# A change to a kernel

A Trainium2 kernel in raw Bass. Each change is traced through the code before it is run; then its result is given, and at the end why.

## The inputs

From the reference program:

~~~python
D_MODEL = 2048
BATCH = 1
SEQ = 512
DEPTH = 1
DEC_BATCH = 8
DEC_SEQ = 8
PAST_LEN = 4096
PAGE_SIZE = 128
D_MIX = D_MODEL
D_CONV = D_MIX // 2
CONV_W = 3
ML_HEADS = 4
ML_DV = (D_MIX // 2) // ML_HEADS
ML_DK = ML_DV // 2
ML_CHUNK = 64
D_FF = ((8 * D_MODEL + 3 * 256 - 1) // (3 * 256)) * 256
EPS = 1e-6
_SPLITS = (D_CONV, D_CONV, D_CONV,
           ML_HEADS * ML_DK, ML_HEADS * ML_DK, ML_HEADS * ML_DV, ML_HEADS * ML_DV,
           ML_HEADS, ML_HEADS)
N_IN = sum(_SPLITS)
_SPLIT_IDX = [sum(_SPLITS[: i + 1]) for i in range(len(_SPLITS) - 1)]
kernel_name = "hybrid_shortconv_mlstm_step"
_drawn_inputs = setup_inputs
def setup_inputs(seed: int = 0) -> dict:
    key = jax.random.key(seed)
    ks = jax.random.split(key, 24)
    nrm = jax.random.normal
    f32 = jnp.float32
    return {
        "x_prompt": nrm(ks[0], (BATCH, SEQ, D_MODEL), f32),
        "x_sample": nrm(ks[1], (DEC_BATCH, DEC_SEQ, D_MODEL), f32),
        "state_conv": nrm(ks[2], (DEPTH, DEC_BATCH, CONV_W - 1, D_CONV), f32),
        "state_mlstm_C": 0.3 * nrm(ks[3], (DEPTH, DEC_BATCH, ML_HEADS, ML_DK, ML_DV), f32),
        "state_mlstm_n": 0.5 * nrm(ks[4], (DEPTH, DEC_BATCH, ML_HEADS, ML_DK), f32),
        "state_mlstm_m": 0.5 * nrm(ks[5], (DEPTH, DEC_BATCH, ML_HEADS), f32),
        "norm1_g": 1.0 + 0.02 * nrm(ks[6], (DEPTH, D_MODEL), f32),
        "w_in": nrm(ks[7], (DEPTH, D_MODEL, N_IN), f32) * D_MODEL ** -0.5,
        "b_igate": -2.0 + 0.1 * nrm(ks[8], (DEPTH, ML_HEADS), f32),
        "b_fgate": jnp.linspace(3.0, 6.0, ML_HEADS, dtype=f32)[None] + 0.1 * nrm(ks[9], (DEPTH, ML_HEADS), f32),
        "conv_w": nrm(ks[10], (DEPTH, CONV_W, D_CONV), f32) * CONV_W ** -0.5,
        "conv_out_g": 1.0 + 0.02 * nrm(ks[11], (DEPTH, D_CONV), f32),
        "mlstm_out_g": 1.0 + 0.02 * nrm(ks[12], (DEPTH, ML_HEADS * ML_DV), f32),
        "w_out": nrm(ks[13], (DEPTH, D_MIX, D_MODEL), f32) * D_MIX ** -0.5,
        "norm2_g": 1.0 + 0.02 * nrm(ks[14], (DEPTH, D_MODEL), f32),
        "w_ffn_gate": nrm(ks[15], (DEPTH, D_MODEL, D_FF), f32) * D_MODEL ** -0.5,
        "w_ffn_up": nrm(ks[16], (DEPTH, D_MODEL, D_FF), f32) * D_MODEL ** -0.5,
        "w_ffn_down": nrm(ks[17], (DEPTH, D_FF, D_MODEL), f32) * D_FF ** -0.5,
        "final_norm_g": 1.0 + 0.02 * nrm(ks[18], (D_MODEL,), f32),
    }
def setup_inputs(seed=0):
    import zlib
    import numpy as np
    out = dict(_drawn_inputs(seed))
    spreads = {}
    factors = {'conv_out_g': 4.746, 'mlstm_out_g': 8.0, 'norm2_g': 4.59, 'final_norm_g': 2.839}
    for name, (base, spread) in spreads.items():
        noise = np.random.default_rng([zlib.crc32(name.encode()), seed]).standard_normal(out[name].shape)
        drawn = base * np.exp(spread * noise) if base else spread * noise
        out[name] = __import__('jax').numpy.asarray(drawn.astype(out[name].dtype))
    for name, factor in factors.items():
        out[name] = (out[name] * factor).astype(out[name].dtype)
    return out
~~~

## The kernel

This version passes the check below. Parts that the changes do not touch are left out, as marked.

~~~python
from contextlib import ExitStack
import concourse.bass as bass
from concourse import mybir
P = 128
ALU = mybir.AluOpType
ACT = mybir.ActivationFunctionType
F32 = mybir.dt.float32
F32R = mybir.dt.float32r
EPS = 1e-6
XTW = 96
BLK_A, BLK_B = 4, 6
ds = bass.ds
class Chain:
    def __init__(self, eng, sem):
        self.eng, self.sem, self.n, self.terms = eng, sem, 0, []
# ... lines 16 to 20 left out
    def link(self, ins):
        ins.then_inc(self.sem, 1)
        self.n += 1
        self.eng.wait_ge(self.sem, self.value())
# ... lines 25 to 27 left out
    def leave(self, start, times, what):
        _, per = self.terms.pop()
        assert self.n - start == per, f"{what}: {self.n - start} links in a round"
        self.n = start + per * times
def hybrid_trunk_step(nc, x_prompt, x_sample, state_conv, state_C, state_n, state_m, norm1_g, w_in,
# ... lines 33 to 35 left out
    TP, D = x_prompt.shape[1], x_prompt.shape[2]
    NB, TS = x_sample.shape[0], x_sample.shape[1]
    T = TP + NB * TS
    HT = T // 2
    KT = D // P
    H, DK, DV = state_C.shape[2:]
    CW, DC = conv_w.shape[1:]
    NG = DC // P
# ... lines 44 to 46 left out
    CH = P
    NC = TP // CH
    SW = T - TP
    XT = T // XTW
    assert T % (2 * XTW) == 0 and DK == P and DV == 2 * P and GH == 2
    assert DC == KT * P // 2 and H * DV == DC and SW == 64 and NC * CH == TP and CW == 3
# ... lines 53 to 59 left out
    V_G1 = V_N + NB * H
    assert V_G1 + KT <= P
    TILES_H = 6 + 3 * GH
    I_OUT = 1 + H * TILES_H
    I_FFN = I_OUT + KT
# ... lines 65 to 76 stand in the diff
    GM = FT // GU
    DK4, DN = 4, 512
    NBD = D // DN
    KC = 2 * DK4
    FS = 2 * KT
    NCH, PPC = FS // KT, KT // 2
# ... lines 83 to 85 left out
    assert FT == GU * GM + 2 and FT - FS == NCD * KC + DK4 and NCD == 1
    BANK_A = (2, 3, 0)
    DOWN_BANK = (2, 3, 1, 4, 0, 5, 6, 7)
    with ExitStack() as ctx:
        sem = lambda name: ctx.enter_context(nc.semaphore(name))
# ... lines 91 to 114 left out
        ss_col = keep("ss_col", [P, XT])
        rstd_col = keep("rstd_col", [P, XT])
        X0 = used[0]
        xhi = keep("xhi", [P, 2 * KT, HT], F32R)
        xlo = keep("xlo", [P, 2 * KT, HT], F32R)
# ... lines 120 to 126 left out
        def region(start):
            pos = [R0 + start]
            def take(name, shape, dt=F32):
                t = at(name, shape, dt, pos[0])
                pos[0] += nbytes(shape)
                assert base + pos[0] <= nc.sbuf_usable_end, (name, base + pos[0])
                return t
            take.pos = pos
            return take
        take = region(0)
        xtok = take("xtok", [XTW, XT, D])
        vrows = take("vrows", [V_G1, P])
        g1_rows = take("g1_rows", [KT, P])
        srows = take("srows", [2 * NB, DC])
# ... lines 141 to 147 stand in the diff
        gate = take("gate", [XTW, XT, 2 * H])
        col = {n: take("col_" + n, [XTW, XT, H]) for n in ("ax", "e", "u", "d", "z", "ln", "rec", "lf")}
        take = region(0)
        row = {n: take("row_" + n, [H, T]) for n in ("li", "lf", "mask", "b", "m", "pre", "l")}
        mprev = take("mprev", [H, NC + NB])
        rows = take("rows", [P, T])
        assert take.pos[0] <= R0 + XB
        take = region(0)
# ... lines 156 to 158 left out
        take = region(XB)
# ... lines 160 to 176 left out
        assert base + R0 + 2 * XB <= nc.sbuf_usable_end
# ... lines 178 to 193 left out
        take = region(cg_at)
# ... lines 195 to 207 left out
        ophi = [at(f"ophi{j}", [P, GK, HT], F32R, a) for j, (a, _) in enumerate(op_at)]
        oplo = [at(f"oplo{j}", [P, GK, HT], F32R, b) for j, (_, b) in enumerate(op_at)]
        opraw = [at(f"opraw{j}", [P, GK, HT], F32, b) for j, (_, b) in enumerate(op_at)]
# ... lines 211 to 226 left out
        cacc = [at(f"cacc{j}", [P, 2, 2, HT], F32, a) for j, a in enumerate((W0 + 10 * OPB, TOP + 11648))]
        assert W0 + 10 * OPB + 4608 <= TOP
        x1t = [at("x1t0", [P, 5, P], F32, TOP + 32384), at("x1t1", [P, 5, P], F32, 2048)]
        HU_AT = (W0, W0 + 18432, W0 + 53248, W0 + 71680)
        hhi = [at(f"hhi{j}", [P, DK4, TP], F32R, a) for j, a in enumerate(HU_AT)]
        hlo = [at(f"hlo{j}", [P, DK4, TP], F32R, a + 8192) for j, a in enumerate(HU_AT)]
        hraw = [at(f"hraw{j}", [P, DK4, TP], F32, a + 8192) for j, a in enumerate(HU_AT)]
        hs = [at(f"hs{j}", [P, DK4, 2, SW], F32R, a + 16384) for j, a in enumerate(HU_AT)]
        hsraw = [at(f"hsraw{j}", [P, DK4, 2, SW], F32, a + 16384) for j, a in enumerate(HU_AT)]
        DW_AT = (X0 + 45056, W0 + 36864, X0, W0 + 71680)
        dwhi = [at(f"dwhi{j}", [P, DK4, DN], F32R, a) for j, a in enumerate(DW_AT)]
        dwlo = [at(f"dwlo{j}", [P, DK4, DN], F32R, a + 8192) for j, a in enumerate(DW_AT)]
        draw = [at(f"draw{j}", [P, DK4, DN], F32, a) for j, a in enumerate((X0 + 28672, X0 + 36864, X0 + 16384))]
# ... lines 240 to 247 left out
        x1_t = nc.dram_tensor("x1_t", [KT, P, T], F32, kind="Internal").ap()
        opr = nc.dram_tensor("opr", [5, P, GK, HT], F32, kind="Internal").ap()
        h_t = nc.dram_tensor("h_t", [FT - FS, P, T], F32, kind="Internal").ap()
        hop = nc.dram_tensor("hop", [7, P, FS // 2, HT], F32, kind="Internal").ap()
        cpart = nc.dram_tensor("cpart", [KT, P, T], F32, kind="Internal").ap()
        x1_tok = nc.dram_tensor("x1_tok", [T, D], F32, kind="Internal").ap()
        ps = ctx.enter_context(nc.psum_tensor("ps", [P, 8, 512], F32))
        ps_flat = ps.rearrange("p a b -> p (a b)")
        pair = lambda i: ps[:, 2 * (i % 2):2 * (i % 2) + 2, 0:HT]
        side = lambda bank, n=T: ps_flat[:, bank * 512:bank * 512 + n]
        side_halves = lambda bank: ps[:, bank:bank + 2, 0:HT]
        conv_pair = lambda i: side_halves(BLK_A + 2 * (i % 2))
        raw_in = [sem("raw_in0"), sem("raw_in1")]
        gained = sem("gained")
        halves_free = sem("halves_free")
# ... lines 263 to 274 stand in the diff
                             "m_ok", "pre_ok", "l_ok", "rows_hi_ok", "rows_lo_ok", "l_t"))
        sel_ok, bc_mm, bc_read = (sem(n) for n in ("sel_ok", "bc_mm", "bc_read"))
        w_exp, w_masked, pool_chain = sem("w_exp"), sem("w_masked"), sem("pool_chain")
        k_s_mm, kt_ok, p_ok, v0_t, v0_ok, v1_t, v1_ok = (
            sem(n) for n in ("k_s_mm", "kt_ok", "p_ok", "v0_t", "v0_ok", "v1_t", "v1_ok"))
        den_ok = sem("den_ok")
        u_mm, state_ok, num_mm, h_ok, us_mm, cs_ok, hsq_ok, hsum_ok, hs_mm, rh_in, rh_ok = (
            sem(n) for n in ("u_mm", "state_ok", "num_mm", "h_ok", "us_mm", "cs_ok", "hsq_ok", "hsum_ok",
                             "hs_mm", "rh_in", "rh_ok"))
        so_ok, ysq_ok, cs_in, c_out = (
            sem(n) for n in ("so_ok", "ysq_ok", "cs_in", "c_out"))
        ssc_ok, ssc_mm, rc_in, rc_ok, mix_heads, mix_hi, mix_lo = (
            sem(n) for n in ("ssc_ok", "ssc_mm", "rc_in", "rc_ok", "mix_heads", "mix_hi", "mix_lo"))
        tails_ok, tail_mm, rows_out = sem("tails_ok"), sem("tail_mm"), sem("rows_out")
        x1_ok, ss2_ok, ss2_mm, r2_in, r2_ok = (
            sem(n) for n in ("x1_ok", "ss2_ok", "ss2_mm", "r2_in", "r2_ok"))
        xsp_st, xres_in, x1_st, xg_ok, t_step, tsum_st, b11_hi, b11_lo, t1_hi, t1_lo = (
            sem(n) for n in ("xsp_st", "xres_in", "x1_st", "xg_ok", "t_step", "tsum_st", "b11_hi", "b11_lo",
                             "t1_hi", "t1_lo"))
        op_hi, op_lo = sem("op_hi"), sem("op_lo")
        g_raw = [sem(f"g_raw{j}") for j in range(6)]
        g_hi, g_lo, g_used, sum_ok = (sem(n) for n in ("g_hi", "g_lo", "g_used", "sum_ok"))
        p1c_ok, p5c_ok, u2c_ok, c11_ok, c22_ok, c12_ok, gz_ok, s_ok, sg_ok, c21_ok, hf_st = (
            sem(n) for n in ("p1c_ok", "p5c_ok", "u2c_ok", "c11_ok", "c22_ok", "c12_ok", "gz_ok", "s_ok",
                             "sg_ok", "c21_ok", "hf_st"))
        xtr_mm, x1t_ok = sem("xtr_mm"), sem("x1t_ok")
        x1t_st = [sem("x1t_st0"), sem("x1t_st1")]
        c_in = [sem(f"c_in{j}") for j in range(2)]
        d_in = [sem(f"d_in{j}") for j in range(3)]
        h_in = [sem(f"h_in{j}") for j in range(3)]
        d_hi, d_lo, d_used, dh_hi, dh_lo, d_bank, d_read = (
            sem(n) for n in ("d_hi", "d_lo", "d_used", "dh_hi", "dh_lo", "d_bank", "d_read"))
        gain_ok, y_half, gfb_in, sq_ok, rf_in, rf_ok, y_ok = (
            sem(n) for n in ("gain_ok", "y_half", "gfb_in", "sq_ok", "rf_in", "rf_ok", "y_ok"))
        acc_in = [sem(f"acc_in{b}") for b in range(NBD)]
        dve_chain, out_done, small_out = sem("dve_chain"), sem("out_done"), sem("small_out")
# ... lines 311 to 315 left out
        def _(sp):
            def load(i, w_k, col, k_halves, first=False):
                for half, (k0, n) in enumerate(k_halves):
                    if not first:
                        sp.wait_ge(lo_done, 4 * (i - 2) + 2 * half + 2)
                        sp.sem_inc(halves_free, 1)
                    sp.dma_start(wraw[:, half, 0:n, :], w_k[:, ds(k0, n), ds(col, P)]).then_inc(raw_in[half], 16)
            full = ((0, 8), (8, 8))
            mix_order = ((MIX_K[0], 8), (MIX_K[8], 8))
# ... lines 325 to 336 stand in the diff
                        h * DV + COL_O, h * DV + (COL_O + P)]
                for g in range(GH):
                    cols += [h * (GH * P) + (c + g * P) for c in (COL_C, COL_X, COL_B)]
                for j, col in enumerate(cols):
                    load(i + j, w_in_k, col, full, first=first and j == 0)
                    if first and j == 0:
                        small_inputs()
            def small_inputs():
                def small(dst, src):
                    sp.dma_start(dst, src).then_inc(small_in, 16)
# ... lines 347 to 354 left out
                small(bias_c[:, 0:H], b_igate.to_broadcast([XTW, H]))
                small(bias_c[:, H:2 * H], b_fgate.to_broadcast([XTW, H]))
# ... lines 357 to 363 left out
            G_SRC = ((w_gate_k, 0), (w_up_k, 0), (w_up_k, GK), (w_gate_k, GK))
            def group_load(m, u, i):
                w_k, k0 = G_SRC[i]
                col = m * (GU * P) + u * P
                slot = (4 * u + i) % 6
                sp.dma_start(graw(slot), w_k[:, k0:k0 + GK, ds(col, P)]).then_inc(g_raw[slot], 16)
# ... lines 370 to 381 left out
            def block_load(d, i):
                k0 = d // PPC * KT + (0, 0, 1, 1)[i]
                col = (2 * (d % PPC) + (0, 1, 1, 0)[i]) * P
                slot = (4 * (FT + d) + i) % 6
                sp.dma_start(graw(slot), w_down_k[:, k0:k0 + KT - 1:2, col:col + P]).then_inc(g_raw[slot], 16)
# ... lines 387 to 397 left out
            def hidden_load(c, j):
                sp.wait_ge(g_used, 7 * (FT + c * PPC - 1) + j + 1)
                done = (d_in[j] if j < 2 else tok_in[j - 2])
                sp.dma_start(opraw[j][:], hop[HOP_ROW[j], :, c * GK:(c + 1) * GK, :]).then_inc(done, 16)
            def sum_load(d):
# ... lines 403 to 412 left out
                src = (x1_t if d < PPC else cpart)[j:j + 2]
                sp.dma_start(cacc[d % 2].rearrange("p n a t -> p n (a t)"), src.rearrange("k p t -> p k t")).then_inc(c_in[d % 2], 16)
            sp.wait_ge(w_used, 4 * I_OUT)
            sp.wait_ge(xsp_st, 16 * KT)
            group_loads(0, 0, first=True)
            sp.wait_ge(w_used, 4 * I_FFN)
            sp.wait_ge(tsum_st, 80 * (GK - 1))
            for j in range(5):
                sp.dma_start(opraw[j + 2][:, 0:GK - 1, :], opr[j][:, 0:GK - 1, :]).then_inc(tok_in[j], 16)
# ... lines 422 to 454 left out
            def down_load(n):
# ... lines 456 to 458 left out
                k0 = FS + c * KC + half * DK4
                sp.dma_start(draw[n % 3][:], w_down_k[:, k0:k0 + DK4, b * DN:(b + 1) * DN]).then_inc(d_in[n % 3], 16)
            def h_load(j):
                src = h_t[j * DK4:(j + 1) * DK4].rearrange("k p t -> p k t")
                sp.dma_start(hraw[j % 4][:], src[:, :, 0:TP]).then_inc(h_in[j], 16)
                sp.dma_start(hsraw[j % 4][:, :, 1, :], src[:, :, TP:T]).then_inc(h_in[j], 16)
# ... lines 465 to 486 left out
            for n, t in enumerate((0, 4, 1, 2, 3)):
# ... lines 488 to 496 left out
        def _(pe):
            halves = (0, 1)
            def gemm(i, hi, lo, ks, sizes, parts, ready=None, between={}):
# ... lines 500 to 502 left out
                for q, size in enumerate(sizes):
                    pe.wait_ge(lo_done, 4 * (i - 1) + q + 1)
                    for s in range(size):
# ... lines 506 to 509 left out
                        k, (out, first, last) = ks[n], where[n]
                        for moving in (hi, lo):
                            for a in halves:
                                pe.matmul(out[:, a, :], whi[:, q, s, :], moving[:, 2 * k + a, :],
                                          start=first and moving is hi, stop=False)
                        for a in halves:
                            mm = pe.matmul(out[:, a, :], wlo[:, q, s, :], hi[:, 2 * k + a, :],
                                           start=False, stop=last)
                        n += 1
                    mm.then_inc(w_used, 1)
            one = lambda out, lhsT, rhs, start=True, stop=True: pe.matmul(out, lhsT, rhs, start=start, stop=stop)
            def idle_work(n, bank=7):
                for _ in range(n):
                    pe.transpose(ps[:, bank, 0:P], ident[:], ident[:])
            pe.wait_ge(const_ok, 2)
            idle_work(IDLE_FIRST)
# ... lines 526 to 558 stand in the diff
                for t in range(XT):
                    mm = pe.transpose(ps[0:XTW, BLK_A, t * 4 * H:(t + 1) * 4 * H], zgf[:, t * XTW:(t + 1) * XTW],
                                      ident[0:4 * H, 0:4 * H])
                mm.then_inc(zg_t, 1)
                pe.wait_ge(small_in, 16 * SMALLS)
                pe.transpose(ps[:, BLK_A + 1, 0:V_G1], vrows[:], ident[0:V_G1, 0:V_G1])
# ... lines 565 to 568 left out
            def spread_rstd():
                pe.wait_ge(diag_ok, 1)
                for t in range(XT):
                    mm = one(ps[:, BLK_B + t // 3, (t % 3) * XTW:(t % 3 + 1) * XTW], ones[0:XTW, :], diag[:, t, :])
                mm.then_inc(rb_mm, 1)
            def gates_by_head():
                pe.wait_ge(lf_c_ok, 1)
                pe.wait_ge(rstd_ok, 1)
                for src, c0, bank in ((gate, 0, BLK_A), (col["lf"], 0, BLK_B)):
                    for t in range(XT):
                        mm = pe.transpose(ps[0:H, bank + t // 3, (t % 3) * XTW:(t % 3 + 1) * XTW],
                                          src[:, t, c0:c0 + H], ident[0:XTW, 0:XTW])
# ... lines 581 to 589 left out
            def head_tile(h, j, between={}):
                i = h * TILES_H + 1 + j
                gemm(i, xhi, xlo, heads, K_FULL, [(KT, pair(1 + j))], between=between)
# ... lines 593 to 595 left out
            def round_of_head(h, last):
# ... lines 597 to 611 left out
                for c in range(NC + 1):
                    n = CH if c < NC else SW
                    tok = slice(c * CH, c * CH + n)
# ... lines 615 to 621 left out
                def v_by_token(bank, src, done):
# ... lines 623 to 673 left out
                if not last:
# ... lines 675 to 707 left out
            def product(m, u, p, bank, start, ks=(0, GK)):
                slot = (7 * u + p) % 3
                pe.wait_ge(g_lo, m * (7 * GU) + (7 * u + p + 1))
                out = ps[:, bank, 0:HT]
# ... lines 712 to 715 left out
                              skip_group_check=True)
                    mm = pe.matmul(out, gw_ring[:, slot, 1, k, :], ophi[p][:, k, :], start=False, stop=k == GK - 1,
                                   skip_group_check=True)
                if ks[1] == GK:
                    mm.then_inc(g_used, 1)
# ... lines 721 to 727 stand in the diff
                mm.then_inc(g_used, 1)
            def turn_pair(d):
                pe.wait_ge(c21_ok, FT + d + 1)
                if d > PPC:
                    pe.wait_ge(x1t_ok, 2 * (d - PPC))
# ... lines 733 to 757 left out
            def first_group():
# ... lines 759 to 767 left out
                for p, bank, start, ready in ((2, bank_a, False, p1c_ok), (3, bank_b, True, None),
# ... lines 769 to 773 left out
                    product(0, 0, p, bank, start, (0, 4))
                    pe.wait_ge(op_lo, 3 * (p - 2) + 3)
                    product(0, 0, p, bank, start, (4, GK))
                    if p == 2:
                        norm_squares()
            def down_group(d):
# ... lines 780 to 782 left out
                for p, bank, start, ready, n in ((0, bank_a, True, c21_ok, g - 2), (1, bank_c, True, c12_ok, g),
# ... lines 784 to 787 left out
                    if d % PPC == 0:
                        whole_product(m, u, p, bank, start, d // PPC)
                    else:
                        if d % PPC == 1:
                            pe.wait_ge(op_lo, 15 + 14 * (d // PPC) + 2 * p + 2)
                        product(m, u, p, bank, start)
# ... lines 794 to 802 left out
            def down_block(x, n, j, t, start, stop):
                out = ps[:, DOWN_BANK[x % 8], :]
                s, w = j % 4, (n % 3 if n < NU - 1 else 3)
                for k in range(DK4):
                    if t < 4:
                        tok = slice(t * P, (t + 1) * P)
# ... lines 809 to 860 left out
        def _(act):
            def hi(i, q, sizes=K_FULL, gain=None):
                s0, n = sum(sizes[2 * (q // 2):q]), sizes[q]
                if gain is None:
                    act.wait_ge(raw_in[q // 2], i * 16)
                else:
                    act.wait_ge(gained, gain)
                act.wait_ge(w_used, 4 * (i - 1) + q + 1)
                act.activation(whi[:, q, 0:n, :], wraw[:, q // 2, s0:s0 + n, :], ACT.Copy).then_inc(hi_done, 1)
            act.dma_start(g1_rows[:], norm1_g.rearrange("l (k p) -> (l k) p", p=P)).then_inc(g1_in, 16)
# ... lines 871 to 896 stand in the diff
            act.activation(rstd_col[0:XTW, :], ss_col[0:XTW, :], ACT.Sqrt).then_inc(rstd_c_ok, 1)
            hi(2, 0, gain=5)
            act.wait_ge(ax_ok, 1)
            act.activation(col["e"][:], col["ax"][:], ACT.Exp, scale=-1.0).then_inc(e_ok, 1)
            act.wait_ge(u_ok, 1)
            act.activation(col["ln"][:], col["u"][:], ACT.Ln).then_inc(ln_ok, 1)
            hi(2, 1, gain=6)
            act.wait_ge(m_ok, 1)
            act.activation(rows[64:64 + H, :], row["m"][:], ACT.Exp, scale=-1.0).then_inc(rows_ok, 1)
            hi(2, 2, gain=7)
            hi(2, 3, gain=8)
# ... lines 908 to 910 left out
            hi(3, 0, gain=9)
            act.activation(rows_hi[:], rows[:], ACT.Copy).then_inc(rows_hi_ok, 1)
            hi(3, 1, gain=10)
            hi(3, 2, gain=11)
# ... lines 915 to 919 left out
            hi(3, 3, gain=12)
            def mix_high(n):
                k = MIX_K[n]
                act.activation(mixhi[:, 2 * k:2 * k + 2, :], mixf[:, 2 * k:2 * k + 2, :],
                               ACT.Copy).then_inc(mix_hi, 1)
            def round_of_head(h, last):
                i = h * TILES_H + 1
                hv = h + 1
                def quarter(j, q):
                    n = i + (j + 1)
                    if last and j == TILES_H - 1:
                        out_hi(0, q)
                    else:
                        hi(n, q, gain=4 * (n - 1) + q + 1)
# ... lines 934 to 958 left out
                act.activation(kf[:], h0[:], ACT.Square)
                act.activation(qf[:], h1[:], ACT.Square).then_inc(hsq_ok, 1)
# ... lines 961 to 966 left out
                act.activation(sqy[:], mixf[:, ds(h * 4, 2), :], ACT.Square).then_inc(ysq_ok, 1)
# ... lines 968 to 997 left out
                act.activation(sqy[:], mixf[:, ds(h * 4 + 2, 2), :], ACT.Square).then_inc(ysq_ok, 1)
# ... lines 999 to 1021 left out
            def pair_done(m):
                act.wait_ge(t_step, m * 4 + 4)
                act.activation(ophi[1][:, ds(m, 1), :], tsum[:, 3:4, :], ACT.Copy).then_inc(t1_hi, 1)
# ... lines 1025 to 1030 left out
            def out_tile(m, p, nxt, before=None, follow=None, last=False):
# ... lines 1032 to 1043 left out
                if p == 0:
                    act.wait_ge(xg_ok, n + 1)
                    act.activation(ophi[0][:, ds(m, 1), :], xg[:, 0, 0:1, :], ACT.Copy).then_inc(b11_hi, 1)
                if last:
                    act.wait_ge(t_step, m * 4 + 1)
                    act.activation(ophi[1][:, m:m + 1, :], tsum[:, 3:4, :], ACT.Copy).then_inc(t1_hi, 1)
                act.activation(sq2[:], x1[:], ACT.Square).then_inc(sq_ok, 1)
# ... lines 1051 to 1074 left out
            def product_hi(m, u, p, early=False):
# ... lines 1076 to 1081 left out
                act.activation(gw_ring[:, (7 * u + p) % 3, 0], source(u, p), ACT.Copy).then_inc(g_hi, 1)
            def whole_copy(m, u, p):
                if p in SUM_OF:
                    act.wait_ge(sum_ok, m * (4 * GU) + (4 * u + SUM_OF[p]))
                else:
                    raw_ready(m, u, RAW_OF[p])
                act.wait_ge(g_used, m * (7 * GU) + (7 * u + p - 2))
                act.activation(gw_whole[:, (7 * u + p) % 3, 0], source(u, p), ACT.Copy).then_inc(g_hi, 1)
            last_pair = (tsum[:, 0:1, :], xg[:, 1, 0:1, :], tsum[:, 1:2, :], xg[:, 1, 1:2, :], tsum[:, 2:3, :])
# ... lines 1091 to 1097 stand in the diff
                g = m * GU + u
                act.wait_ge(g_used, m * (7 * GU) + (7 * u + p + 1))
                if not (isinstance(g, int) and g == 0):
                    act.wait_ge(read_ok, g)
                act.activation(to[:], ps[:, bank, 0:HT], ACT.Copy).then_inc(done, 1)
# ... lines 1103 to 1117 left out
            def group(m, u, first=False, root=False, last=False):
# ... lines 1119 to 1134 left out
                product_hi(m, u, 5)
                if last:
                    hidden_hi(0, 0)
                product_hi(m, u, 6)
                if last:
# ... lines 1140 to 1146 stand in the diff
                act.wait_ge(c21_ok, FT + d + 1)
                j = 2 * (d % PPC)
                act.dma_start(cpart[j:j + 2].rearrange("k p t -> p k t"), cacc[d % 2].rearrange("p n a t -> p n (a t)")).then_inc(tsum_st if d % 2 else x1_st, 16)
            def turned_out(d):
                for n in range(2):
# ... lines 1152 to 1155 left out
                    act.activation(x1t[n][:, 0:4, :], ps[:, 5 + 2 * n, :].rearrange("p (t c) -> p t c", c=P), ACT.Copy)
                    act.activation(x1t[n][0:SW, 4, :], ps[0:SW, 6, n * P:(n + 1) * P], ACT.Copy).then_inc(x1t_ok, 1)
                for n in range(2):
                    i = 2 * (d - PPC) + n
                    act.wait_ge(x1t_ok, i + 1)
                    col = slice(i * P, (i + 1) * P)
# ... lines 1162 to 1205 left out
            out_tile(KT // 2 - 1, 1, begin, last=True)
            act.wait_ge(t_step, 4 * GK)
            act.wait_ge(w_used, 4 * I_FFN)
# ... lines 1209 to 1231 left out
            for g in range(FS // GU * GU, FT):
                group(g // GU, g % GU, last=g == FT - 1)
            for d in range(NCH * PPC):
                down_group(d)
            def down_hi(n):
                act.wait_ge(d_in[n % 3], 16 * (n // 3 + 1) + (16 * NCH if n % 3 < 2 else 0))
# ... lines 1238 to 1241 left out
                act.activation(dwhi[n % 3 if n < NU - 1 else 3][:], draw[n % 3][:], ACT.Copy).then_inc(d_hi, 1)
            def h_hi(j):
                act.wait_ge(h_in[j], 32)
                act.activation(hhi[j % 4][:], hraw[j % 4][:], ACT.Copy)
                act.activation(hs[j % 4][:, :, 0, :], hsraw[j % 4][:, :, 1, :], ACT.Copy).then_inc(dh_hi, 1)
# ... lines 1247 to 1259 left out
            def square(place, n, t, b):
                act.wait_ge(d_read, X_END + place * NBD + b + 1)
                act.wait_ge(sq_ok, KT + n)
                r = slice(0, SW) if t == SAMPLE else slice(0, P)
                act.activation(junk[r], acc[r, t, b * DN:(b + 1) * DN], ACT.Square,
                               accum_out=ssd[r, t, b:b + 1]).then_inc(sq_ok, 1)
            def root(n, t):
                r = slice(0, SW) if t == SAMPLE else slice(0, P)
# ... lines 1268 to 1270 left out
            for n, t in enumerate(order):
                for b in range(NBD):
                    square(n + 1, n * NBD + b, t, b)
# ... lines 1274 to 1280 left out
            act.activation(ylast[:, 0:D // 2], ylast[:, 0:D // 2], ACT.Copy, scale=ssr[:, 3:4]).then_inc(y_half, 1)
            act.wait_ge(y_half, 1)
            act.dma_start(y_prompt.rearrange("l t d -> (l t) d")[3 * P:TP, 0:D // 2], ylast[:, 0:D // 2]).then_inc(out_done, 16)
            act.wait_ge(small_out, 16 * 6)
        @block.gpsimd
        def _(pool):
            pool.memset(ident[:], 0.0).then_inc(const_ok, 1)
# ... lines 1288 to 1294 stand in the diff
                for part, src in ((0, xhi), (1, xlo)):
                    pool.dma_start(xsp[:, part, k:k + 2, :].rearrange("p k t -> p (k t)"),
                                       src[:, 2 * k:2 * k + 4, :].bitcast(F32).rearrange("p a b -> p (a b)")).then_inc(xsp_st, 16)
            for h in range(H):
                pool.wait_ge(w_exp, h + 1)
# ... lines 1300 to 1322 left out
            for b in range(NBD):
                col = slice(b * DN, (b + 1) * DN)
# ... lines 1325 to 1327 left out
        def _(dve):
# ... lines 1329 to 1331 left out
            tt, ts, stt = dve.tensor_tensor, dve.tensor_scalar, dve.scalar_tensor_tensor
            def gain(i, q, col):
# ... lines 1334 to 1337 left out
            def low(i, q, sizes=K_FULL):
                s0, n = sum(sizes[2 * (q // 2):q]), sizes[q]
                dve.wait_ge(hi_done, 4 * (i - 1) + q + 1)
                tt(wlo[:, q, 0:n, :], wraw[:, q // 2, s0:s0 + n, :], whi[:, q, 0:n, :].bitcast(F32),
                   ALU.subtract).then_inc(lo_done, 1)
            def split(i, q, col=None, sizes=K_FULL):
                if col is not None:
                    if q == 0:
                        gain(i, 0, col)
                    if q < 3:
                        gain(i, q + 1, col)
                low(i, q, sizes)
            def split_out(i, q):
                if q in (1, 2):
                    gain(i, q + 1, V_MIX - NG)
                low(i, q)
            def tile_done(i):
                dve.wait_ge(w_used, 4 * i + 4)
            def to_rms(out, total, n):
                link(ts(out, total, 1.0 / n, EPS, ALU.mult, ALU.add))
            link(dve.memset(gw[:].bitcast(F32), 0.0))
            dve.memset(ones[:], 1.0)
            dve.wait_ge(g1_t, 1)
            dve.tensor_copy(vecs[:, V_G1:V_G1 + KT], ps[:, 0, 0:KT]).then_inc(tile_read, 1)
# ... lines 1362 to 1395 stand in the diff
            dve.wait_ge(rstd_c_ok, 1)
            for t in range(XT):
                ins = ts(diag[:, t, :], ident[0:XTW, 0:XTW], rstd_col[0:XTW, t:t + 1], None, ALU.mult)
            ins.then_inc(diag_ok, 1)
            dve.wait_ge(zg_t, 1)
            dve.wait_ge(small_in, 16 * SMALLS)
            link(dve.tensor_copy(zc[:], ps[0:XTW, BLK_A, 0:XT * 4 * H].rearrange("p (t c) -> p t c", c=4 * H)))
            link(tt(gate[:], zc[:, :, 0:2 * H], zc[:, :, 2 * H:4 * H], ALU.add))
            link(tt(gate[:], gate[:], rstd_col[0:XTW, :].unsqueeze(2).to_broadcast([XTW, XT, 2 * H]), ALU.mult))
            link(tt(gate[:], gate[:], bias_c[:].unsqueeze(1).to_broadcast([XTW, XT, 2 * H]), ALU.add))
            f = gate[:, :, H:2 * H]
            stt(col["ax"][:], f, -1.0, f, ALU.mult, ALU.max).then_inc(ax_ok, 1)
            split(2, 0, V_G1)
# ... lines 1409 to 1412 left out
            link(ts(r["d"][:], r["u"][:], 1.0, None, ALU.subtract))
# ... lines 1414 to 1420 left out
            stt(r["lf"][:], f, 0.0, r["z"][:], ALU.min, ALU.subtract).then_inc(lf_c_ok, 1)
            dve.wait_ge(vec_t, 1)
            dve.tensor_copy(vecs[:, 0:V_G1], ps[:, BLK_A + 1, 0:V_G1])
            dve.tensor_copy(conv_state[:], ps[:, BLK_A + 1, P:2 * P].rearrange("p (g r) -> p g r", r=16))
            split(2, 1, V_G1)
            dve.wait_ge(rb_mm, 1)
            dve.tensor_copy(rstd[:], side_halves(BLK_B)).then_inc(rstd_ok, 1)
            dve.wait_ge(rstd_ok, 1)
# ... lines 1429 to 1440 left out
            ins = dve.tensor_tensor_scan(r["m"][:, 0:TP], r["lf"][:, 0:TP], r["li"][:, 0:TP], 0.0, ALU.add, ALU.max)
            for b in range(NB):
                s = slice(TP + b * TS, TP + (b + 1) * TS)
                ins = dve.tensor_tensor_scan(r["m"][:, s], r["lf"][:, s], r["li"][:, s], m0[:, b:b + 1],
                                             ALU.add, ALU.max)
            ins.then_inc(m_ok, 1)
            dve.wait_ge(m_ok, 1)
            split(2, 2, V_G1)
            tile_done(1)
            stt(qf[:], pair(1), QS, rstd[:], ALU.mult, ALU.mult).then_inc(tile_read, 1)
            split(2, 3, V_G1)
# ... lines 1452 to 1454 left out
            tt(r["l"][:], r["li"][:], r["b"][:], ALU.subtract).then_inc(l_ok, 1)
            tt(rows[0:H, :], r["b"][:], r["m"][:], ALU.subtract).then_inc(row_a_ok, 1)
# ... lines 1457 to 1463 left out
            tt(rows_lo[:], rows[:], rows_hi[:].bitcast(F32), ALU.subtract).then_inc(rows_lo_ok, 1)
# ... lines 1465 to 1479 left out
            def round_of_head(h, last):
# ... lines 1481 to 1490 left out
                def evac(ins):
                    ins.then_inc(tile_read, 1)
# ... lines 1493 to 1526 left out
                def v_evac(half, bank, ok):
                    cols = slice(half * P, (half + 1) * P)
                    dve.tensor_copy(vt[:, 0:NC, cols], ps[:, bank, :].rearrange("p (c v) -> p c v", v=P))
                    dve.tensor_copy(vt[0:SW, NC, cols], ps[0:SW, bank + 1, 0:P]).then_inc(ok, 1)
# ... lines 1531 to 1571 left out
                def conv_sum(g):
# ... lines 1573 to 1582 left out
                    ins = tt(cv[:], cv[:], rstd[:], ALU.mult)
                    if last and g == 1:
                        ins.then_inc(tails_ok, 1)
# ... lines 1586 to 1606 left out
                for c in range(1, NC):
                    ins = ts(qn[:, c * CH:(c + 1) * CH], qa[:, c * CH:(c + 1) * CH], cst[:, c - 1, DV:DV + 1],
                             None, ALU.mult)
                ins.then_inc(state_ok, 1)
# ... lines 1611 to 1624 left out
                for j, hh in ((0, flat(h0)), (1, flat(h1))):
                    tt(hh[:, 0:TP], ps[:, 4 + j, :], em[:, 0:TP], ALU.mult)
                    ins = tt(hh[:, TP:T], ps[:, 7, j * SW:(j + 1) * SW], em[:, TP:T], ALU.mult)
                ins.then_inc(h_ok, 1)
# ... lines 1629 to 1635 left out
                for b in range(NB):
                    ins = stt(cs[:, b, :], cs[:, b, :], sc[:, NC + b:NC + b + 1],
                              ps[:, 4 + b // 2, (b % 2) * DV:(b % 2 + 1) * DV], ALU.mult, ALU.add)
                ins.then_inc(cs_ok, 1)
# ... lines 1640 to 1659 left out
                for j, hh in ((0, h0), (1, h1)):
                    link(stt(hh[:], hh[:], gml[:, j:j + 1], rh[:], ALU.mult, ALU.mult))
                    ins = tt(mixf[:, ds(h * 4 + (2 * NG + 2 * j), 2), :], hh[:], so[:, j], ALU.mult)
                if last:
                    ins.then_inc(mix_heads, 1)
# ... lines 1665 to 1696 left out
            def mix_low(n):
                k = MIX_K[n]
                dve.wait_ge(mix_hi, n + 1)
                tt(mixlo[:, 2 * k:2 * k + 2, :], mixf[:, 2 * k:2 * k + 2, :],
                   mixhi[:, 2 * k:2 * k + 2, :].bitcast(F32), ALU.subtract).then_inc(mix_lo, 1)
# ... lines 1702 to 1724 left out
            def first_low(m):
                dve.wait_ge(b11_hi, m + 1)
                tt(oplo[0][:, ds(m, 1), :], xg[:, 0, 0:1, :], ophi[0][:, ds(m, 1), :].bitcast(F32),
                   ALU.subtract).then_inc(b11_lo, 1)
# ... lines 1729 to 1731 left out
            def first_sum(m):
# ... lines 1733 to 1736 left out
                tt(tsum[:, 3, :], xg[:, 0, 1, :], xg[:, 0, 0, :], ALU.subtract).then_inc(t_step, 1)
            def later_sums(m):
                tt(tsum[:, 1, :], xg[:, 1, 1, :], xg[:, 0, 1, :], ALU.subtract).then_inc(t_step, 1)
                dve.wait_ge(t_step, m * 4 + 2)
                tt(tsum[:, 0, :], xg[:, 1, 1, :], tsum[:, 3, :], ALU.subtract).then_inc(t_step, 1)
                dve.wait_ge(t_step, m * 4 + 3)
                tt(tsum[:, 2, :], xg[:, 1, 0, :], tsum[:, 0, :], ALU.subtract).then_inc(t_step, 1)
            def second_low(m):
                dve.wait_ge(t1_hi, m + 1)
                tt(oplo[1][:, ds(m, 1), :], tsum[:, 3:4, :], ophi[1][:, ds(m, 1), :].bitcast(F32),
                   ALU.subtract).then_inc(t1_lo, 1)
# ... lines 1748 to 1779 left out
            def weight_sum(m, u, n):
# ... lines 1781 to 1788 left out
                elif n == 2:
                    raw_ready(m, u, 0)
                    dve.wait_ge(sum_ok, before + 1)
                    tt(a21, a11, a21, ALU.subtract).then_inc(sum_ok, 1)
                elif n == 3:
                    dve.wait_ge(sum_ok, before + 2)
                    dve.wait_ge(g_lo, split_before + 1)
                    tt(a11, wsum[:], a11, ALU.subtract).then_inc(sum_ok, 1)
                else:
# ... lines 1798 to 1800 left out
                    tt(wsum[:], a12, a11, ALU.subtract).then_inc(sum_ok, 1)
            def product_low(m, u, p):
                dve.wait_ge(g_hi, m * (7 * GU) + (7 * u + p + 1))
                slot = (7 * u + p) % 3
                tt(gw_ring[:, slot, 1], source(u, p), gw_ring[:, slot, 0].bitcast(F32), ALU.subtract).then_inc(g_lo, 1)
            last_pair = (tsum[:, 0:1, :], xg[:, 1, 0:1, :], tsum[:, 1:2, :], xg[:, 1, 1:2, :], tsum[:, 2:3, :])
            def operand_low(j):
                last = GK - 1
                for n, (k0, k1, src) in enumerate(((last, GK, last_pair[j]), (0, 4, opraw[j + 2][:, 0:4, :]),
                                                   (4, last, opraw[j + 2][:, 4:last, :]))):
                    dve.wait_ge(op_hi, 3 * j + n + 1)
                    tt(oplo[j + 2][:, k0:k1, :], src, ophi[j + 2][:, k0:k1, :].bitcast(F32),
                       ALU.subtract).then_inc(op_lo, 1)
# ... lines 1814 to 1871 left out
            def pair_sum(m, u, n):
# ... lines 1873 to 1877 left out
                tt(out, a, b, ALU.subtract).then_inc(t_step, 1)
# ... lines 1879 to 1922 left out
            def hidden_low(c, j):
                dve.wait_ge(g_used, 7 * (FT + c * PPC) + j + 1)
                for n, (k0, k1) in enumerate(((0, 4), (4, GK))):
                    dve.wait_ge(op_hi, 15 + 14 * c + 2 * j + n + 1)
                    tt(oplo[j][:, k0:k1, :], opraw[j][:, k0:k1, :], ophi[j][:, k0:k1, :].bitcast(F32),
                       ALU.subtract).then_inc(op_lo, 1)
# ... lines 1929 to 1934 left out
            def add_block(d, n):
                g = FT + d
                bank_a = BANK_A[g % 3]
                block, bank, used, done = (((0, 0), 1, 4, c11_ok), ((1, 1), bank_a, 5, c22_ok),
# ... lines 1939 to 1943 left out
                tt(a, ps[:, bank, 0:HT], a, ALU.add).then_inc(done, 1)
# ... lines 1945 to 2023 left out
            def down_low(n):
                dve.wait_ge(d_hi, n + 1)
                w = n % 3 if n < NU - 1 else 3
                tt(dwlo[w][:], draw[n % 3][:], dwhi[w][:].bitcast(F32), ALU.subtract).then_inc(d_lo, 1)
            def h_low(j):
# ... lines 2029 to 2031 left out
                tt(hs[s][:, :, 1, :], hsraw[s][:, :, 1, :], hs[s][:, :, 0, :].bitcast(F32),
                   ALU.subtract).then_inc(dh_lo, 1)
# ... lines 2034 to 2091 left out
            def normed(n, t):
                dve.wait_ge(rf_ok, n + 1)
                r = rows_of(t)
                stt(acc[r, t, :], acc[r, t, :], ssr[r, t:t + 1], gfb[r], ALU.mult, ALU.mult).then_inc(y_ok, 1)
# ... lines 2096 to 2126 left out
def kernel(**inputs):
# ... lines 2128 to 2131 left out
    xp, xs = inputs["x_prompt"].shape, inputs["x_sample"].shape
    _, nb, heads, dk, dv = inputs["state_mlstm_C"].shape
# ... lines 2134 to 2147 left out
~~~

## The check

Each version is built for the chip and then run in the instruction-level simulator with its race detector on. The run must end, and the outputs must be finite and agree with the reference within bounds. A version can fail by a data race, a semaphore race, a deadlock, NaN or inf, wrong values, a read of memory that it has not written, or a refusal by the build. The simulator fills memory that was never written with NaN and refuses most reads of bytes that still belong to an earlier tile. The race detector takes semaphore waits and drains, with what follows from them, as order. Queue order serves between TensorE's matmuls and transposes, except in the row-tile case below; on another engine it does not order a compute instruction's write after an earlier compute instruction's read, whatever the distance. It also counts as data races, when nothing orders them, two engines on one PSUM bank and 32-partition quadrant, reads included; two matmuls from different row tiles of one tiling mode into one bank and quadrant; and two Pool instructions in which different Q7 cores both read or both write the same 16 partitions, the cores being counted from each operand's start partition. A wait on an engine's compute instruction covers its earlier compute instructions. Most reads of SBUF or PSUM bytes last written under another tensor's name are refused, padding included.

## Change 1, to the kernel above

~~~diff
--- before.py
+++ after.py
@@ -65,12 +65,11 @@
     K_FULL = (4, 4, 4, 4)
     assert sum(K_FULL) == KT
     MIX_K = tuple(range(NG, KT)) + tuple(range(NG))
-    X_PIECES = ((0, 2), (2, 2), (4, 4), (8, 4), (12, 4))
+    XU = 2 * XT
+    KU = KT // 2
     SMALLS = 10
-    SQ_ACT = 4
-    IDLE_FIRST, IDLE_X, IDLE_PIECE = 6, 14, (2, 8)
-    X_LAST = {k0 + n - 1: b for b, (k0, n) in enumerate(X_PIECES)}
-    assert sum(n for _, n in X_PIECES) == KT
+    SQ_ACT = 3
+    IDLE_FIRST, IDLE_X = 6, 10
     QS = float(DK) ** -0.5
     GK = KT // 2
     GU = 6
@@ -141,7 +140,7 @@
         gw_raw = take("gw_raw", [P, KT, 2 * H])
         gw = take("gw", [P, KT, P], F32R)
         diag = take("diag", [XTW, XT, XTW])
-        ss_part = take("ss_part", [XTW, XT, len(X_PIECES)])
+        ss_part = take("ss_part", [XTW, XT, 1])
         zg = take("zg", [4 * H, 2, HT])
         bias_c = take("bias_c", [XTW, 2 * H])
         zc = take("zc", [XTW, XT, 4 * H])
@@ -263,12 +262,12 @@
         hi_done, lo_done = sem("hi_done"), sem("lo_done")
         w_used = sem("w_used")
         tile_read = sem("tile_read")
-        tok_in = [sem(f"tok_in{b}") for b in range(len(X_PIECES))]
+        tok_in = [sem(f"tok_in{b}") for b in range(XT)]
         g1_in, gw_in, small_in = sem("g1_in"), sem("gw_in"), sem("small_in")
         const_ok, xt_done, rows_ok = sem("const_ok"), sem("xt_done"), sem("rows_ok")
         x_hi, x_lo, g1_t, vec_t = (sem(n) for n in ("x_hi", "x_lo", "g1_t", "vec_t"))
-        gw_g, gw_hi, gw_lo, ss_ok, diag_ok, rb_mm, rb_rec, rstd_c_ok, rstd_ok = (
-            sem(n) for n in ("gw_g", "gw_hi", "gw_lo", "ss_ok", "diag_ok", "rb_mm", "rb_rec", "rstd_c_ok",
+        gw_hi, gw_lo, ss_ok, diag_ok, rb_mm, rb_rec, rstd_c_ok, rstd_ok = (
+            sem(n) for n in ("gw_hi", "gw_lo", "ss_ok", "diag_ok", "rb_mm", "rb_rec", "rstd_c_ok",
                              "rstd_ok"))
         zg_t, lf_c_ok, gates_t, row_a_ok, ax_ok, e_ok, u_ok, ln_ok, m_ok, pre_ok, l_ok, rows_hi_ok, rows_lo_ok, l_t = (
             sem(n) for n in ("zg_t", "lf_c_ok", "gates_t", "row_a_ok", "ax_ok", "e_ok", "u_ok", "ln_ok",
@@ -325,12 +324,10 @@
             xp = x_prompt.rearrange("l t d -> (l t) d")
             xs = x_sample.rearrange("b t d -> (b t) d")
             last = TP - (XT - 1) * XTW
-            for b, (k0, n) in enumerate(X_PIECES):
-                c = slice(k0 * P, (k0 + n) * P)
-                sp.dma_start(xtok[:, 0:XT - 1, c],
-                             xp[0:TP - last, c].rearrange("(t p) d -> p t d", p=XTW)).then_inc(tok_in[b], 16)
-                sp.dma_start(xtok[0:last, XT - 1, c], xp[TP - last:TP, c]).then_inc(tok_in[b], 16)
-                sp.dma_start(xtok[last:XTW, XT - 1, c], xs[:, c]).then_inc(tok_in[b], 16)
+            for t in range(XT - 1):
+                sp.dma_start(xtok[:, t, :], xp[t * XTW:(t + 1) * XTW, :]).then_inc(tok_in[t], 16)
+            sp.dma_start(xtok[0:last, XT - 1, :], xp[TP - last:TP, :]).then_inc(tok_in[XT - 1], 16)
+            sp.dma_start(xtok[last:XTW, XT - 1, :], xs[:, :]).then_inc(tok_in[XT - 1], 16)
             def head(h, first=False):
                 i = h * TILES_H + 1
                 cols = [h * DK + COL_Q, h * DK + COL_K, h * DV + COL_V, h * DV + (COL_V + P),
@@ -526,33 +523,29 @@
             pe.wait_ge(g1_in, 16)
             pe.transpose(ps[:, 0, 0:KT], g1_rows[:], ident[0:KT, 0:KT]).then_inc(g1_t, 1)
             idle_work(IDLE_X)
-            def gates(k):
-                pe.wait_ge(x_lo, k + 1)
-                for moving in (xhi, xlo):
-                    for a in range(2):
+            def gates(a):
+                pe.wait_ge(x_lo, XU // 2 * (a + 1))
+                for k in range(KT):
+                    for moving in (xhi, xlo):
                         mm = pe.matmul(pair(0)[:, a, :], gw[:, k, :], moving[:, 2 * k + a, :],
                                        start=k == 0 and moving is xhi, stop=k == KT - 1 and moving is xlo)
-                if k % 4 == 3:
-                    mm.then_inc(w_used, 1)
-            piece = {k0: b for b, (k0, _) in enumerate(X_PIECES)}
-            for k in range(KT):
-                if k >= 3:
-                    pe.wait_ge(x_lo, k - 2)
-                if k in piece:
-                    if 0 < piece[k] < 3:
-                        idle_work(IDLE_PIECE[piece[k] - 1], 2 * (k % 3 + 1))
-                    pe.wait_ge(tok_in[piece[k]], 16 * 3)
-                for t in range(XT):
-                    p0 = 2 * (k % 3 + 1) + t // 3
-                    mm = pe.transpose(ps[:, p0, (t % 3) * XTW:(t % 3 + 1) * XTW],
+                    if k % KU == KU - 1:
+                        mm.then_inc(w_used, 1)
+            for n in range(XU):
+                t, kh = n // 2, n % 2
+                if n >= 3:
+                    pe.wait_ge(x_lo, n - 2)
+                if kh == 0:
+                    pe.wait_ge(tok_in[t], 16 if t < XT - 1 else 32)
+                for i in range(KU):
+                    k = kh * KU + i
+                    mm = pe.transpose(ps[:, 2 + 2 * (n % 3) + i // 4, (i % 4) * XTW:(i % 4 + 1) * XTW],
                                       xtok[:, t, k * P:(k + 1) * P], ident[0:XTW, 0:XTW])
                 mm.then_inc(xt_done, 1)
-                if k == 3:
-                    pe.wait_ge(gw_lo, 1)
-                if k >= 3:
-                    gates(k - 3)
-            for k in range(KT - 3, KT):
-                gates(k)
+                if n == XU - 4:
+                    pe.wait_ge(gw_lo, 2)
+                    gates(0)
+            gates(1)
             def gates_by_token():
                 pe.wait_ge(tile_read, 2)
                 zgf = flat(zg)
@@ -721,7 +714,7 @@
             def whole_product(m, u, p, bank, start, c):
                 slot = (7 * u + p) % 3
                 pe.wait_ge(g_lo, m * (7 * GU) + (7 * u + p + 1))
-                pe.wait_ge(d_in[p] if p < 2 else tok_in[p - 2], 16 * (c + 1) + (0 if p < 2 else 64))
+                pe.wait_ge(d_in[p] if p < 2 else tok_in[p - 2], 16 * (c + 1) + (0 if p < 2 else 32))
                 for k in range(GK):
                     mm = pe.matmul(ps[:, bank, 0:HT], gw_whole[:, slot, 0, k, :], opraw[p][:, k, :],
                                    start=start and k == 0, stop=k == GK - 1, skip_group_check=True)
@@ -871,26 +864,25 @@
             act.dma_start(gw_raw[:], w_in_k[:, :, COL_G:COL_G + 2 * H]).then_inc(gw_in, 16)
             act.wait_ge(const_ok, 2)
             act.activation(rstd_col[:, 0:1], ident[:, 0:1], ACT.Copy)
-            act.wait_ge(gw_g, 1)
+            act.wait_ge(gw_lo, 1)
             act.activation(gw[:, :, 0:2 * H], gw_raw[:], ACT.Copy).then_inc(gw_hi, 1)
-            def square(b, t):
-                k0, n = X_PIECES[b]
-                x = xtok[:, t, k0 * P:(k0 + n) * P]
-                act.activation(x, x, ACT.Square, accum_out=ss_part[:, t, b:b + 1]).then_inc(ss_ok, 1)
-            squares = []
-            for k in range(KT):
-                p0 = 2 * (k % 3 + 1)
-                act.wait_ge(xt_done, k + 1)
-                act.activation(xhi[:, 2 * k:2 * k + 2, :], ps[:, p0:p0 + 2, 0:HT], ACT.Copy).then_inc(x_hi, 1)
-                if k in X_LAST:
-                    squares += [(X_LAST[k], t) for t in range(SQ_ACT)]
-                if squares:
-                    square(*squares.pop(0))
-                if k in (KT - 4, KT - 2):
-                    q = (k - (KT - 4)) // 2
-                    hi(1, q, gain=q + 1)
-            for b, t in squares:
-                square(b, t)
+            def square(t):
+                x = xtok[:, t, :]
+                act.activation(x, x, ACT.Square, accum_out=ss_part[:, t, 0:1]).then_inc(ss_ok, 1)
+            def unit(n):
+                t, kh = n // 2, n % 2
+                cols = slice((t % 3) * XTW, (t % 3 + 1) * XTW)
+                own = lambda v: v.rearrange("p (h b k a) t -> p h b k a t", h=2, b=2, a=2)[:, kh, :, :, t // 3, cols]
+                bank = 2 + 2 * (n % 3)
+                return ps[:, bank:bank + 2, 0:4 * XTW].rearrange("p b (k t) -> p b k t", t=XTW), own
+            for n in range(XU):
+                src, own = unit(n)
+                act.wait_ge(xt_done, n + 1)
+                act.activation(own(xhi), src, ACT.Copy).then_inc(x_hi, 1)
+                if n in (5, 7):
+                    hi(1, n // 2 - 2, gain=n // 2 - 1)
+            for t in range(SQ_ACT):
+                square(t)
             hi(1, 2, gain=3)
             hi(1, 3, gain=4)
             act.wait_ge(rb_rec, 1)
@@ -1091,7 +1083,7 @@
             def operand_last_hi(j):
                 act.activation(ophi[j + 2][:, GK - 1:GK, :], last_pair[j], ACT.Copy).then_inc(op_hi, 1)
             def operand_hi(j):
-                act.wait_ge(tok_in[j], 16 * 3 + 16)
+                act.wait_ge(tok_in[j], 16 * 2)
                 for k0, k1 in ((0, 4), (4, GK - 1)):
                     act.activation(ophi[j + 2][:, k0:k1, :], opraw[j + 2][:, k0:k1, :], ACT.Copy).then_inc(op_hi, 1)
             def keep_copy(m, u, p, to, bank, read_ok, done):
@@ -1140,7 +1132,7 @@
                     hidden_hi(0, 1)
                 h_store(m, u)
             def hidden_hi(c, j):
-                act.wait_ge(d_in[j] if j < 2 else tok_in[j - 2], 16 * (c + 1) + (0 if j < 2 else 64))
+                act.wait_ge(d_in[j] if j < 2 else tok_in[j - 2], 16 * (c + 1) + (0 if j < 2 else 32))
                 for k0, k1 in ((0, 4), (4, GK)):
                     act.activation(ophi[j][:, k0:k1, :], opraw[j][:, k0:k1, :], ACT.Copy).then_inc(op_hi, 1)
             def sum_store(d):
@@ -1288,7 +1280,7 @@
             pool.wait_ge(const_ok, 1)
             pool.affine_select(out=ident[:], in_=ident[:], compare_op=ALU.not_equal, fill=1.0, base=0,
                                pattern=[[-1, P]], channel_multiplier=1).then_inc(const_ok, 1)
-            pool.wait_ge(xt_done, KT)
+            pool.wait_ge(rb_rec, 1)
             pool.memset(qz[:], 0.0).then_inc(const_ok, 1)
             def spill(h, j):
                 k = h * (KT // H) + 2 * j
@@ -1362,34 +1354,34 @@
             dve.wait_ge(tile_read, 1)
             dve.wait_ge(gw_in, 16)
             g1 = vecs[:, V_G1:V_G1 + KT].unsqueeze(2).to_broadcast([P, KT, 2 * H])
-            tt(gw_raw[:], gw_raw[:], g1, ALU.mult).then_inc(gw_g, 1)
+            tt(gw_raw[:], gw_raw[:], g1, ALU.mult).then_inc(gw_lo, 1)
+            dve.wait_ge(gw_lo, 1)
             dve.wait_ge(gw_hi, 1)
             tt(gw[:, :, 2 * H:4 * H], gw_raw[:], gw[:, :, 0:2 * H].bitcast(F32), ALU.subtract).then_inc(gw_lo, 1)
             dve.memset(ssq_c[:], 0.0)
-            def square(b, t):
-                k0, n = X_PIECES[b]
-                x = xtok[:, t, k0 * P:(k0 + n) * P]
-                return stt(x, x, 1.0, x, ALU.mult, ALU.mult, accum_out=ss_part[:, t, b:b + 1])
-            squares = []
-            for k in range(KT):
-                p0 = 2 * (k % 3 + 1)
-                dve.wait_ge(x_hi, k + 1)
-                tt(xlo[:, 2 * k:2 * k + 2, :], ps[:, p0:p0 + 2, 0:HT],
-                   xhi[:, 2 * k:2 * k + 2, :].bitcast(F32), ALU.subtract).then_inc(x_lo, 1)
-                if k in X_LAST:
-                    squares += [(X_LAST[k], t) for t in range(SQ_ACT, XT)]
-                if squares and k % 2:
-                    square(*squares.pop(0))
-                if k in (KT - 4, KT - 2):
-                    split(1, (k - (KT - 4)) // 2, V_G1)
-            for b, t in squares:
-                ins = square(b, t)
+            def square(t):
+                x = xtok[:, t, :]
+                return stt(x, x, 1.0, x, ALU.mult, ALU.mult, accum_out=ss_part[:, t, 0:1])
+            def unit(n):
+                t, kh = n // 2, n % 2
+                cols = slice((t % 3) * XTW, (t % 3 + 1) * XTW)
+                own = lambda v: v.rearrange("p (h b k a) t -> p h b k a t", h=2, b=2, a=2)[:, kh, :, :, t // 3, cols]
+                bank = 2 + 2 * (n % 3)
+                return ps[:, bank:bank + 2, 0:4 * XTW].rearrange("p b (k t) -> p b k t", t=XTW), own
+            for n in range(XU):
+                src, own = unit(n)
+                dve.wait_ge(x_hi, n + 1)
+                tt(own(xlo), src, own(xhi).bitcast(F32), ALU.subtract).then_inc(x_lo, 1)
+                if n in (5, 7):
+                    split(1, n // 2 - 2, V_G1)
+            for t in range(SQ_ACT, XT):
+                ins = square(t)
             link(ins)
             tile_done(0)
             dve.tensor_copy(zg[:], pair(0)[0:4 * H]).then_inc(tile_read, 1)
             split(1, 2, V_G1)
             split(1, 3, V_G1)
-            dve.wait_ge(ss_ok, len(X_PIECES) * SQ_ACT)
+            dve.wait_ge(ss_ok, SQ_ACT)
             link(dve.tensor_reduce(ss_col[0:XTW, :], ss_part[:], mybir.AxisListType.X, ALU.add))
             to_rms(ss_col[0:XTW, :], ss_col[0:XTW, :], D)
             dve.reciprocal(ss_col[0:XTW, :], ss_col[0:XTW, :]).then_inc(rb_rec, 1)
~~~

### Trace

1. The hunks in order.
 - Constants: X_PIECES, IDLE_PIECE and X_LAST go; XU = 12 and KU = 8 come in, SQ_ACT becomes 3, IDLE_X 10.
 - `ss_part` shrinks to [96, 6, 1].
 - `tok_in` grows from 5 to 6 semaphores; `gw_g` goes.
 - SP loads x by token tile.
 - PE transposes by unit n (token tile, half of the k range), banks 2 to 7; `gates(a)` runs one token half at a time in banks 0 and 1.
 - `whole_product`, `operand_hi` and `hidden_hi` get new `tok_in` counts.
 - ACT and DVE evacuate by unit through the `own` view; whole-row squares come after the loop.
 - `gw_lo` now carries two steps.
 - Pool waits on `rb_rec` before the `qz` memset.

2. Sizes: T = 576, HT = 288, XT = 6, KT = 16. For the loads, last = 512 - 480 = 32. Tiles 0 to 4 take prompt rows 0 to 479 and increment their semaphore by 16 each. Tile 5 takes rows 480 to 511 into partitions 0 to 31 and 64 sample rows into 32 to 95, by two DMAs, total 32. PE waits `16 if t < XT - 1 else 32`. Only the full sum is waited for, so the shared semaphore on tile 5 is sound; every xtok byte is written.

3. Do later `tok_in` totals agree? Semaphores 0 to 4 start at 16. The `opraw[j + 2]` loads add 16: 32, and `operand_hi` waits `16 * 2`. Hidden loads add 16 for each c: at c = 0 the total is 48, and `16 * (c + 1) + 32` is 48; at c = 1 it is 64 on both sides. The old base of 48 gave 64 in `operand_hi`, so each count fell by exactly 32. `tok_in[5]` has no later printed use.

4. Transposes and banks. Unit 0 has t = 0, kh = 0, banks 2 and 3; i = 0 to 3 fill columns 0 to 383 of bank 2, i = 4 to 7 bank 3. Unit 2 uses 6 and 7, unit 3 returns to 2 and 3. `if n >= 3: pe.wait_ge(x_lo, n - 2)`: unit 3 waits for 1, unit 8 for 6, unit 11 for 9. DVE increments x_lo after its read and itself waits for `x_hi`, so both readers of the pair have finished. ACT reads unit n while DVE reads unit n-1 on another pair. No two engines meet in a bank. Bank 0's earlier g1 columns are read before `tile_read` 1, well before the DVE loop; gates wait for x_lo 6, later.

5. Does the view match? `own` splits 32 rows as h, b, k, a = 2, 2, 4, 2: row = 16h + 8b + 2k + a, that is 2 * (8*kh + 4*b + k) + a. The transpose puts k index kh*8 + i with i = 4b + k in bank b at column k*96. a = t // 3 and cols (t % 3)*96 agree: t = 4 is a = 1, columns 96 to 191. Twelve units cover 2 halves of k and 6 tiles, hence all of xhi and xlo. Shapes are [128, 2, 4, 96] on every operand, three free dims; the Trainium skill's page on the Vector engine's operands gives the two-tensor layout as three 3-D patterns, and its SBUF page counts the partitions apart in the channel count. One input is in PSUM, one in SBUF, which is allowed.

6. Deadlock around `hi(1, 0)`? ACT after unit 5 waits for gained 1 and w_used 1. w_used comes from `gates(0)`, issued after unit 8's transposes. Unit 8 waits x_lo 6, and DVE increments that at n = 5, before `split(1, 0)`. x_hi 6 was incremented before ACT's `hi`. Units 6 and 7 need x_lo 4 and 5. So PE reaches unit 8, then gw_lo 2 and x_lo 6, both met; `gates(0)` increments w_used at k = 7 and 15, to 2. ACT's hi(1, 0) and, after unit 7, hi(1, 1) with w_used 2 and gained 2 run. DVE's low waits hi_done 1, then 2. The DVE gain runs ahead: split(1, 0) makes gained 2, split(1, 1) makes 3, split(1, 2) 4. Closed for the middle.

7. The end of the loop: PE unit 9 needs x_lo 7, given once ACT leaves hi(1, 0). `gates(1)` waits `6 * 2` = 12, the whole loop. It raises w_used to 4. hi(1, 2) needs w_used 3 and gained 3, hi(1, 3) needs 4 and 4; DVE's `tile_done(0)` needs 4. Nothing waits back.

8. Does `gates(0)` read while others write? It reads rows 2k; from unit 6 on, ACT and DVE write a = 1, rows 2k + 1. Rows interleave but share no byte. Each a has its own bank and its own start at k = 0 with xhi, stop at k = 15 with xlo. The two groups in banks 0 and 1 do not clear each other's bits, as the Trainium skill's PSUM page limits a clear to one bank.

9. `gw_lo`: DVE increments to 1 after the gain multiply; ACT waits 1, writes the high part, and increments gw_hi; DVE waits gw_hi before the step that makes 2. The second increment cannot come before ACT has passed its wait, so value 1 has one meaning. PE's wait moved to 2. The linked memset of gw precedes the first increment.

10. Squares overwrite xtok in place. ACT does t = 0 to 2 after xt_done 12, so every transpose has read. DVE does t = 3 to 5 after x_hi 12, which ACT gives only after xt_done 12. The tiles differ. `link(ins)` covers DVE's three, and `ss_ok` reaches 3 = SQ_ACT before `tensor_reduce`. All six columns of ss_part are written, and the reduce over one element gives [96, 6].

11. Pool: xt_done now ends at 12, so the old wait for 16 would never pass; `rb_rec` 1 comes after squares, gates and reduction. Would anything before rb_rec need const_ok 3? Printed waits there ask for at most 2. Readers of qz lie in left-out lines; the printed chain to rb_rec holds no dependence on Pool's work behind that wait.

12. `ss_part` shrinks, so the following tensors of the region move down; no space grows. Removed names in left-out lines, or a wait there for x_lo 16, cannot be judged. Printed lines contain none.

13. Forecast: no fault found. The riskiest new access is `gates(0)` reading the a = 0 rows beside ACT and DVE writes of the a = 1 rows, closed by `pe.wait_ge(x_lo, XU // 2 * (a + 1))` and the `t // 3` index. The hi(1, 0) wait inside the loop is next, closed by x_lo 6 being incremented before `split(1, 0)`. A pass is expected.

Verdict before the run: it passes the check (chance of passing: 83 in 100).

### Result

The version passed the check. It also gave the right result on a Trainium2 chip.

## Why change 1 passed

A near version read memory that it had not written, or went out of bounds:

~~~text
RuntimeError: Attempt to read data for sbuf tensor xtok_65 (id: 22) accessed memory that's potentially conflicting with
  - qz_127 (line 93, 
~~~

From that version to this one:

~~~diff
--- before.py
+++ after.py
@@ -1281,5 +1281,5 @@
             pool.affine_select(out=ident[:], in_=ident[:], compare_op=ALU.not_equal, fill=1.0, base=0,
                                pattern=[[-1, P]], channel_multiplier=1).then_inc(const_ok, 1)
-            pool.wait_ge(xt_done, XU)
+            pool.wait_ge(rb_rec, 1)
             pool.memset(qz[:], 0.0).then_inc(const_ok, 1)
             def spill(h, j):
~~~

The riskiest place is Pool's `pool.memset(qz[:], 0.0)`. The near version's message names a read of `xtok` conflicting with `qz`, so the two share bytes; `qz`'s address is left out.

The change puts the squares after the unit loops: ACT squares whole `xtok` rows for t = 0 to 2, DVE for t = 3 to 5. These reads start only after the transposes. `xt_done` at 12 says the transposes have read `xtok`, nothing about the squares. The near version waited on `xt_done` with `XU`, so the memset could come before a square; likely one of those was the refused read.

`pool.wait_ge(rb_rec, 1)` orders it. `rb_rec` is incremented by DVE's `reciprocal`, which follows `link(ins)` after DVE's squares and `dve.wait_ge(ss_ok, SQ_ACT)`, three increments for ACT's three. Both square streams, and the transposes they followed, have ended. The check's rule decides it: most reads of bytes last written under another tensor's name are refused.

The old kernel's `pool.wait_ge(xt_done, KT)` passed with piece squares spread through the loop, some still pending when it was met. Likely `qz` covered only columns already squared; without its address this cannot be settled.

The trace in hindsight. The forecast was right. Step 11 came nearest, saying `rb_rec` 1 "comes after squares, gates and reduction", and step 10 supplied the two orders behind that. Neither said that `qz` shares bytes with `xtok`, so step 11 treated the new wait mainly as the repair of a count that stops at 12, and step 13 ranked `gates(0)` as riskiest. Step 11 left the readers of `qz` to unseen lines, and step 12 the uses of removed names; the pass settles both for this build and run.

To carry over. When reads of a buffer are moved behind a loop, check whether the wait guarding the next tensor on those bytes follows the moved reads, or only the loop's earlier readers.
